# A change to a kernel

A Trainium2 kernel in Tile for eight cores. Each change is traced through the code before it is run; then its result is given, and at the end why.

## The inputs

From the reference program:

~~~python
D_MODEL = 1024
BATCH = 1
SEQ = 1024
DEPTH = 2
N_MIXERS = 2
PLE_DIM = 256
FFN_HIDDEN = ((8 * D_MODEL // 3 + 255) // 256) * 256
DA_HEADS = 8
DA_HEAD_DIM = D_MODEL // (2 * DA_HEADS)
Q_BLOCK = 128
NA_HEADS = 16
NA_HEAD_DIM = D_MODEL // NA_HEADS
GRID_W = 64
NA_KR = 8
NA_KC = 16
NORM_EPS = 1e-6
SUBLN_EPS = 1e-5
kernel_name = "hybrid_diffattn_natten_encoder"
_drawn_inputs = setup_float32
def setup_float32(seed: int = 0) -> dict:
    key = jax.random.key(0)
    ks = jax.random.split(key, 24)
    n_a = (DEPTH + 1) // 2
    n_b = DEPTH // 2
    D, F = D_MODEL, FFN_HIDDEN
    f32 = jnp.float32
    def nrm(k, shape, scale):
        return jax.random.normal(k, shape, f32) * scale
    return {
        "x": nrm(ks[0], (BATCH, SEQ, D), 1.0),
        "p": nrm(ks[1], (DEPTH, BATCH, SEQ, PLE_DIM), 1.0),
        "norm_mix": 1.0 + nrm(ks[2], (DEPTH, D), 0.05),
        "norm_ffn": 1.0 + nrm(ks[3], (DEPTH, D), 0.05),
        "norm_ple": 1.0 + nrm(ks[4], (DEPTH, D), 0.05),
        "norm_final": 1.0 + nrm(ks[5], (D,), 0.05),
        "da_w_qkv": nrm(ks[6], (n_a, D, 3 * D), D ** -0.5),
        "da_w_o": nrm(ks[7], (n_a, D, D), D ** -0.5),
        "da_lambda_q1": nrm(ks[8], (n_a, DA_HEAD_DIM), 0.1),
        "da_lambda_k1": nrm(ks[9], (n_a, DA_HEAD_DIM), 0.1),
        "da_lambda_q2": nrm(ks[10], (n_a, DA_HEAD_DIM), 0.1),
        "da_lambda_k2": nrm(ks[11], (n_a, DA_HEAD_DIM), 0.1),
        "da_subln": 1.0 + nrm(ks[12], (n_a, 2 * DA_HEAD_DIM), 0.05),
        "na_w_qkv": nrm(ks[13], (n_b, D, 3 * D), D ** -0.5),
        "na_b_qkv": nrm(ks[14], (n_b, 3 * D), 0.02),
        "na_rpb": nrm(ks[15], (n_b, NA_HEADS, 2 * NA_KR - 1, 2 * NA_KC - 1), 0.5),
        "na_w_o": nrm(ks[16], (n_b, D, D), D ** -0.5),
        "ffn_w_gate": nrm(ks[17], (DEPTH, D, F), D ** -0.5),
        "ffn_w_up": nrm(ks[18], (DEPTH, D, F), D ** -0.5),
        "ffn_w_down": nrm(ks[19], (DEPTH, F, D), F ** -0.5),
        "ple_w_proj": nrm(ks[20], (DEPTH, PLE_DIM, D), PLE_DIM ** -0.5),
        "ple_w_gate": nrm(ks[21], (DEPTH, D, D), D ** -0.5),
    }
def setup_float32(seed=0):
    import zlib
    import numpy as np
    out = dict(_drawn_inputs(seed))
    spreads = {}
    factors = {'norm_ple': 6.074, 'da_lambda_k1': 8.0, 'da_lambda_q2': 8.0, 'na_b_qkv': 4.336}
    for name, (base, spread) in spreads.items():
        noise = np.random.default_rng([zlib.crc32(name.encode()), seed]).standard_normal(out[name].shape)
        drawn = base * np.exp(spread * noise) if base else spread * noise
        out[name] = __import__('jax').numpy.asarray(drawn.astype(out[name].dtype))
    for name, factor in factors.items():
        out[name] = (out[name] * factor).astype(out[name].dtype)
    return out
def setup_inputs():
    return {k: jnp.asarray(v).astype(jnp.bfloat16) for k, v in setup_float32(0).items()}
~~~

## The kernel

This version passes the check below. Parts that the changes do not touch are left out, as marked.

~~~python
import math
from contextlib import ExitStack
import numpy as np
import ml_dtypes
import concourse.bass as bass
from concourse import mybir
from concourse.libnrt import PhysicalAddress, get_dma_mask_from_physical, logical_to_physical_core_id
BF = mybir.dt.bfloat16
F32 = mybir.dt.float32
AF = mybir.ActivationFunctionType
ALU = mybir.AluOpType
AX = mybir.AxisListType
ALL8 = ("core_a", "core_b", "hbm")
GROUPS = [list(range(8))]
D = 1024
FF = 2816
def input_shard_spec():
    return {
        "x": (None, ALL8, None),
        "p": (None, None, ALL8, None),
        "na_rpb": (None, ALL8, None, None),
    }
def _consts():
# ... lines 24 to 34 left out
    for c in range(8):
        s8 = 8.0 * 2.0 ** (-(c + 1))
        left = np.stack([-s8 * one, -s8 * one, s8 * hi, s8 * lo])
        kpos[c, 0] = 1.0
        kpos[c, 1:, 0] = left[:, None, :]
        kpos[c, 1:, 1] = -left[:, None, :]
        corr[c] = -2.0 * s8 * np.maximum(d[None, :] - d[:, None], 0)
    cols = np.arange(64)
    cs = np.clip(cols - 8, 0, 48)
    ok = (cols[None, :] >= cs[:, None]) & (cols[None, :] < cs[:, None] + 16)
    mask = np.where(ok, 0.0, -1e30).astype(np.float32)
    mask = np.concatenate([mask[::-1], mask[::-1]], 0)
# ... lines 47 to 52 left out
def kernel(tc, ins, outs):
# ... lines 54 to 61 left out
    rpb_pad = nc.dram_tensor("rpb_pad", [30, 128], BF)
    lam_init = 0.8 - 0.6 * math.exp(0.0)
    V, S, G, T, Y = nc.vector, nc.scalar, nc.gpsimd, nc.tensor, nc.sync
    x = ins["x"]
    PSUM = bass.MemoryType.PSUM
    es = ExitStack()
    ET = mybir.EngineType
    ORD = {ET.PE, ET.Activation, ET.DVE, ET.Pool, ET.SP}
    const = es.enter_context(tc.tile_pool(name="const", bufs=1))
    wpool = es.enter_context(tc.tile_pool(name="w", bufs=13))
    acts = es.enter_context(tc.tile_pool(name="acts", bufs=1))
    idf = const.tile([128, 2, 128], BF, name="idf")
    ident, flip = idf[:, 0, :], idf[:, 1, :]
    gnat = [const.tile([n, 128], BF, name=f"gnat{n}") for n in (16, 32)]
    gT = const.tile([128, 3, 2, 8], F32, name="gT")
    neghalf = const.tile([128, 2], F32, name="neghalf")
    idones = const.tile([128, 2, 128], F32, name="idones")
    G.memset(idones[:, 1, :], 1.0)
    G.memset(neghalf[:], -0.5)
    neglam = const.tile([128, 1], F32, name="neglam")
    subl = const.tile([128, 1], F32, name="subl")
    h = acts.tile([128, D], F32, name="h")
    hb = acts.tile([128, D], BF, name="hb")
    hT = acts.tile([128, 8, 128], BF, name="hT")
    xown = acts.tile([128, D], BF, name="xown")
    pps = acts.tile([128, 2, 256], BF, name="pps")
    pT = acts.tile([128, 2, 2, 128], BF, name="pT")
    pp = acts.tile([128, 2, D], BF, name="pp")
    recv = acts.tile([128, 8, 128], BF, name="recv")
    send = acts.tile([128, 8, 128], BF, name="send")
    recv2 = acts.tile([128, 8, 128], BF, name="recv2")
    send2 = acts.tile([128, 8, 128], BF, name="send2")
    aT = acts.tile([128, 22, 128], BF, name="aT")
    gfin = acts.tile([128, D], BF, name="gfin")
    wq1 = acts.tile([128, 8, 3, 128], BF, name="wq1")
    bias = acts.tile([128, 15, 64], BF, name="bias")
    bq = acts.tile([128, 3], F32, name="bq")
    bvr = acts.tile([128, 128], BF, name="bvr")
    def std(src2d):
        nk = src2d.shape[0] // 128
        def load(gate):
            t = wpool.tile([128, nk, 1024], BF, name="wt", tag="w")
            if gate is not None:
                G.tensor_copy(t[0:1, 0, 0:1], gate)
            Y.dma_start(out=t[:], in_=src2d.rearrange("(k p) c -> p k c", p=128))
            return t
        return load
    late = []
    def gu_load(layer, c):
        gsrc = ins["ffn_w_gate"][layer].rearrange("(k p) f -> p k f", p=128)
        usrc = ins["ffn_w_up"][layer].rearrange("(k p) f -> p k f", p=128)
        def load(gate):
            t = wpool.tile([128, 8, 512], BF, name="gu", tag="w")
            if gate is not None:
                G.tensor_copy(t[0:1, 0, 0:1], gate)
                G.tensor_copy(t[0:1, 0, 256:257], gate)
            Y.dma_start(out=t[:, :, 0:256], in_=gsrc[:, :, c * 256:(c + 1) * 256])
            def up(gate=None):
                if gate is not None:
                    G.tensor_copy(t[0:1, 0, 256:257], gate)
                Y.dma_start(out=t[:, :, 256:512], in_=usrc[:, :, c * 256:(c + 1) * 256])
            if (layer, c) in ((0, 6), (1, 7)):
                late.append(up)
            else:
                up()
            return t
        return load
    def wp_load(gate):
        t = wpool.tile([128, 2, 2, 1024], BF, name="wpt", tag="w")
        Y.dma_start(out=t[:], in_=ins["ple_w_proj"].rearrange("l (k p) c -> p l k c", p=128))
        return t
    plan = [wp_load]
    for layer in range(2):
        w_o = ins["da_w_o"][0] if layer == 0 else ins["na_w_o"][0]
        plan += [std(w_o[i * 512:(i + 1) * 512, :]) for i in range(2)]
        plan += [gu_load(layer, c) for c in range(11)]
        plan += [std(ins["ffn_w_down"][layer, i * 512:min(i * 512 + 512, FF), :]) for i in range(6)]
        plan += [std(ins["ple_w_gate"][layer, i * 512:(i + 1) * 512, :]) for i in range(2)]
    issued = []
    def issue_to(n, gate=None):
        while len(issued) < n:
            issued.append(plan[len(issued)](gate))
            gate = None
    def weight(i):
        issue_to(i + 1)
        return issued[i]
    def rstd(pool, ss, n, eps, tag):
        r = pool.tile([128, n], F32, name=f"rs_{tag}")
        ms = pool.tile([128, n], F32, name=f"ms_{tag}")
        G.tensor_scalar(ms[:], ss, eps, None, ALU.add)
        G.tensor_tensor(r[:], ms[:], neghalf[:, 0:n], ALU.pow)
        return r
    PIECES = [(0, 1), (1, 2), (2, 4), (4, 6), (6, 8)]
    A2A = "R P S F -> S P R F"
    def opened(dsts, n):
        stack = ExitStack()
        cc = stack.enter_context(tc.collective(replica_groups=GROUPS, shared_outs=[d[:] for d in dsts], sems=n))
        return cc, stack
    def alltoall(cc, stack, dst, src):
        cc.remote_dma_broadcast_einops(dst[:], src[:], remote_sem=cc.sems[0], rearrange=A2A)
        cc.wait_inc(cc.sems[0], 16, acquire=[dst[:]])
        stack.close()
    def at(tiles, k, pieces=None):
        for (a, b), t in zip(pieces or PIECES, tiles):
            if k < b:
                return t[:, :, k - a, :]
    def fold(w, a0, a1, layer, ks=range(8), eng=None):
        for k in ks:
            w2 = w[:, k, a0:a1, :].rearrange("p a c -> p (a c)")
            (eng or V).tensor_scalar(w2, w2, gT[:, 0, layer, k:k + 1], None, ALU.mult)
    with tc.tile_pool(name="l0", bufs=1) as l0, \
         tc.tile_pool(name="ps0", bufs=2, space=PSUM) as ps0:
        Q = l0.tile([128, 2, 1024], BF, name="Q")
        K = l0.tile([128, 2, 2, 1024], BF, name="K")
        Vt = l0.tile([128, 8, 132], BF, name="Vt")
        corr = l0.tile([128, 128], BF, name="corr")
        negm = l0.tile([128, 2, 2, 2, 66], BF, name="negm")
        G.memset(negm[:], 0.0)
        mx = l0.tile([128, 8, 2, 2], F32, name="mx")
        def unit_a(j, i):
# ... lines 182 to 184 left out
            if j == 0 and i % 3 == 2:
                sa = ps0.tile([128, 512], F32, name="sa", tag="tp", bufs=1)
            else:
                sa = ps0.tile([128, 512], F32, name="sa", tag="sa")
# ... lines 189 to 199 left out
        def row_max(j):
            V.tensor_reduce(negm[:, j % 2, :, :, 64], mx[:, 2 * j:2 * j + 2], AX.X, ALU.max, negate=True)
        def finish_a(j):
            pm = ps0.tile([128, 2, 2, 128], F32, name="pm", tag="tp", bufs=1)
            for m in range(2):
                for q2 in range(2):
                    T.matmul(pm[0:66, m, q2, :], negm[:, j % 2, q2, m, :], ident, start=True, stop=True)
            S.copy(Q[64:65, :, j * 256:(j + 1) * 256], pm[64:65].rearrange("p m a b -> p m (a b)"))
        with tc.tile_pool(name="l0a", bufs=1) as l0a:
            wq = l0a.tile([128, 8, 3, 128], BF, name="wq")
            xA = [l0a.tile([128, 8, b - a, 128], BF, name=f"xA{a}") for a, b in PIECES]
            xn = l0a.tile([128, D], BF, name="xn")
            ss = l0a.tile([128, 2], F32, name="ss")
            sub_row = l0.tile([1, 128], BF, name="sub_row")
            lam4 = l0.tile([128, 4, 64], BF, name="lam4")
            brow = l0.tile([3, 128], BF, name="brow")
            msk = l0.tile([128, 64], BF, name="msk")
            rp = l0.tile([30, 128], BF, name="rp")
            tab = l0.tile([128, 15, 64], BF, name="tab")
            wsrc = ins["da_w_qkv"][0].rearrange("(k p) c -> p k c", p=128)
            def ld_wq(j):
                q, me = (S, pid_s) if j < 2 else (Y, pid)
                q.dma_start(out=wq[:, :, j, :], in_=wsrc[:, :, bass.ds(me * 128 + j * 1024, 128)])
            with tc.manual_schedule(engines=ORD):
                cc, stack = opened(xA, 5)
                wz = l0a.tile([128, 512], BF, name="wz")
                V.memset(wz[:], 0.0)
                wm = ps0.tile([128, 512], F32, name="wm", tag="sb", bufs=3)
                def warm_x(n, w=512):
                    for i in range(n):
                        T.matmul(wm[:, 0:w], wz[:, 0:128], wz[:, 0:w], start=True, stop=True)
# ... lines 231 to 239 left out
                pid = nc.sync.partition_id()
                S.activation(xn[:, 0:512], xown[:, 0:512], AF.Square, scale=1.0 / 32, accum_out=ss[:, 0:1])
                V.scalar_tensor_tensor(xn[:, 512:1024], xown[:, 512:1024], 1.0 / 1024, xown[:, 512:1024], ALU.mult, ALU.mult,
                                       accum_out=ss[:, 1:2])
                ms = l0a.tile([128, 1], F32, name="msx")
                V.tensor_scalar(ms[:], ss[:, 1:2], ss[:, 0:1], 1e-6, ALU.add, ALU.add)
                rsx = l0a.tile([128, 1], F32, name="rsx")
                G.tensor_tensor(rsx[:], ms[:], neghalf[:, 0:1], ALU.pow)
                tpg = ps0.tile([128, 16], BF, name="tpg", tag="tp", bufs=1)
                T.transpose(tpg[:], gnat[0][:], ident[0:16, 0:16])
# ... lines 250 to 252 left out
                for i, (a, b) in enumerate(PIECES):
                    cs = slice(a * 128, b * 128)
                    V.tensor_scalar(xn[:, cs], xown[:, cs], rsx[:], None, ALU.mult)
                for i, (a, b) in enumerate(PIECES):
                    tpx = ps0.tile([128, b - a, 128], BF, name=f"tpx{i}", tag=("po", "sa", "po", "sa", "tp")[i],
# ... lines 258 to 261 left out
                    if i % 2:
                        V.tensor_copy(hT[:, a:b, :], tpx[:])
                    else:
                        S.copy(hT[:, a:b, :], tpx[:])
                    cc.remote_dma_broadcast_einops(xA[i][:], hT[:, a:b, :], remote_sem=cc.sems[i],
# ... lines 267 to 297 left out
                for n in range(2):
                    pqs[0, n] = ps0.tile([128, 512], F32, name="pq", tag="sb", bufs=3)
                for n in range(2):
                    pqs[1, n] = ps0.tile([128, 512], F32, name="pk", tag="po")
                def mm_qk(j, n, i):
                    for k in range(*PIECES[i]):
                        T.matmul(pqs[j, n][:], wq[:, k, j, :], at(xA, k)[:, n * 4:(n + 1) * 4, :],
                                 start=(k == 0), stop=(k == 7))
                def ev_q(n):
                    cs = slice(n * 512, (n + 1) * 512)
                    for m in range(2):
                        S.copy(Q[0:64, m, cs], pqs[0, n][m * 64:(m + 1) * 64, :])
                def ev_k(n):
                    cs = slice(n * 512, (n + 1) * 512)
                    for m in range(2):
                        S.copy(K[0:64, 0, m, cs], pqs[1, n][m * 64:(m + 1) * 64, :])
                def dup_k(n, m):
                    cs = slice(n * 512, (n + 1) * 512)
                    V.tensor_copy(K[0:64, 1, m, cs], K[0:64, 0, m, cs])
                pvs = {}
                def mm_v(tt):
                    n = tt // 4
                    if tt % 4 == 0:
                        pvs[n] = ps0.tile([128, 4, 128], F32, name="pv", tag="sb", bufs=3)
                    for k in range(8):
                        T.matmul(pvs[n][:, tt % 4, :], at(xA, k)[:, tt, :], wq[:, k, 2, :],
                                 start=(k == 0), stop=(k == 7))
                    if tt % 4 == 3:
                        S.copy(Vt[:, n * 4:(n + 1) * 4, 0:128], pvs[n][:])
# ... lines 327 to 364 left out
        with tc.tile_pool(name="l0p", bufs=1) as l0p, tc.tile_pool(name="l0s", bufs=3) as l0s:
            PT = [l0p.tile([128, 8, 2, 256], BF, name=f"PT{i}") for i in range(2)]
            def unit_b(j, kt):
                sb = ps0.tile([128, 2, 256], F32, name="sb", tag="sb", bufs=3)
                qa, qb = 2 * j, 2 * j + 1
                ks = slice(kt * 128, (kt + 1) * 128)
                q0 = j * 256
                for m in range(2):
                    o = sb[:, m, :]
                    KL, KR = K[0:69, 0, m, ks], K[0:69, 1, m, ks]
# ... lines 375 to 378 left out
                    elif kt == qa:
                        T.matmul(o, KL, Q[0:69, m, q0:q0 + 256], start=True, stop=False)
                        T.matmul(o[:, 0:128], corr[:], ident, start=False, stop=True)
                    else:
                        T.matmul(o[:, 0:128], KR, Q[0:69, m, q0:q0 + 128], start=True, stop=True)
                        T.matmul(o[:, 128:256], KL, Q[0:69, m, q0 + 128:q0 + 256], start=True, stop=False)
                        T.matmul(o[:, 128:256], corr[:], ident, start=False, stop=True)
                S.activation(PT[j % 2][:, kt], sb[:], AF.Exp, scale=0.125)
            pos = {}
            def av_start(j):
                for q2 in range(2):
                    if j < 3:
                        po = ps0.tile([128, 2, 132], F32, name="po", tag="po")
                        pos[j, q2] = [po[:, m, :] for m in range(2)]
                    else:
                        pos[j, q2] = [ps0.tile([128, 132], F32, name=f"po{m}", tag=("sa", "po")[q2])[:] for m in range(2)]
            def av_mm(j, q2, m, kt):
                T.matmul(pos[j, q2][m][:, 0:129], PT[j % 2][:, kt, m, q2 * 128:(q2 + 1) * 128], Vt[:, kt, 0:129],
                         start=(kt == 0), stop=(kt == 7))
            st = {}
            def fin(j, i, q2s=(0, 1)):
                late = j >= 2
                if i == 0 and q2s[0] == 0:
                    st["r"] = l0s.tile([128, 2, 2], F32, name="r")
                    st["o2"] = l0s.tile([128, 2, 128], F32, name="o2")
                    st["o1"] = l0s.tile([128, 2, 129], F32, name="o1")
                    V.memset(st["o1"][:, :, 128:129], (128 * 1e-5) ** 0.5)
                    st["oss"] = l0s.tile([128, 2], F32, name="oss")
                    st["rs"] = l0s.tile([128, 2], F32, name="rs")
                    st["on"] = l0s.tile([128, 2, 129], BF, name="on")
                r, o2, o1, oss, rs, on = (st[k] for k in ("r", "o2", "o1", "oss", "rs", "on"))
                if i == 4:
                    c = slice(q2s[0], q2s[-1] + 1)
                    G.tensor_tensor(rs[:, c], oss[:, c], neghalf[:, 0:len(q2s)], ALU.pow)
                for q2 in q2s:
                    if i == 0:
                        for m in range(2):
                            V.reciprocal(r[:, q2, m:m + 1], pos[j, q2][m][:, 128:129])
                    if i == 1 and j < 3:
                        if q2 == 0:
                            r2 = st["r2"] = l0s.tile([128, 2], F32, name="r2")
                            V.tensor_scalar(r2[:], r[:, :, 1], neglam[:], None, ALU.mult)
                        S.activation(o2[:, q2, :], pos[j, q2][1][:, 0:128], AF.Copy, scale=st["r2"][:, q2:q2 + 1])
                    elif i == 1:
                        V.tensor_scalar(o2[:, q2, :], pos[j, q2][1][:, 0:128], r[:, q2, 1:2], neglam[:], ALU.mult, ALU.mult)
                    if i == 2:
                        V.scalar_tensor_tensor(o1[:, q2, 0:128], pos[j, q2][0][:, 0:128], r[:, q2, 0:1], o2[:, q2, :], ALU.mult, ALU.add)
                    if i == 3:
                        if j == 2:
                            V.scalar_tensor_tensor(on[:, q2, :], o1[:, q2, :], 1.0 / 128, o1[:, q2, :], ALU.mult, ALU.mult,
                                                   accum_out=oss[:, q2:q2 + 1])
                        else:
                            S.activation(on[:, q2, :], o1[:, q2, :], AF.Square, scale=128 ** -0.5, accum_out=oss[:, q2:q2 + 1])
                    if i == 5:
                        V.tensor_scalar(on[:, q2, 0:128], o1[:, q2, 0:128], rs[:, q2:q2 + 1], None, ALU.mult)
                if i == 6:
                    tpo = ps0.tile([128, len(q2s), 128], BF, name="tpo", tag="tp", bufs=1)
# ... lines 436 to 438 left out
                    if late:
                        V.tensor_scalar(dst, tpo[:], subl[:], None, ALU.mult)
                    else:
                        S.activation(dst, tpo[:], AF.Copy, scale=subl[:])
            def av_tail(j, i):
                if i == 0:
                    for q2 in range(2):
                        av_mm(j, q2, 0, 7)
                for kt in range(8):
                    av_mm(j, i, 1, kt)
            def small():
                tpsb = ps0.tile([128, 64], BF, name="tpsb", tag="tp", bufs=1)
                T.transpose(tpsb[:, 16:48], gnat[1][:], ident[0:32, 0:32])
                T.transpose(tpsb[:, 0:1], sub_row[:], ident[0:1, 0:1])
                T.transpose(tpsb[:, 4:7], brow[:], ident[0:3, 0:3])
                S.copy(gT[:, 1:3].rearrange("p a l k -> p (a l k)"), tpsb[:, 16:48])
                S.activation(subl[:], tpsb[:, 0:1], AF.Copy, scale=1.0 - lam_init)
                V.tensor_copy(bq[:], tpsb[:, 4:7])
                V.tensor_scalar(bq[:, 0:1], bq[:, 0:1], 0.125, None, ALU.mult)
            def small1():
                ldot = l0.tile([128, 2, 64], F32, name="ldot")
                lsum = st["lsum"] = l0.tile([128, 2], F32, name="lsum")
                l4 = lam4[:].rearrange("p (a b) d -> p a b d", b=2)
                V.tensor_tensor(ldot[:], l4[:, :, 0, :], l4[:, :, 1, :], ALU.mult)
                V.tensor_reduce(lsum[:], ldot[:], AX.X, ALU.add)
            def small2():
                lexp = st["lexp"] = l0.tile([128, 2], F32, name="lexp")
                S.activation(lexp[:], st["lsum"][:], AF.Exp)
            def small3():
                lexp = st["lexp"]
                V.tensor_tensor(neglam[:], lexp[:, 1:2], lexp[:, 0:1], ALU.subtract)
                V.tensor_scalar(neglam[:], neglam[:], -lam_init, None, ALU.add)
            FIN = {2: (0, 1), 3: (2,), 4: (3,), 5: (4,), 6: (5,), 7: (6,)}
            def periods():
# ... lines 473 to 504 left out
            def pt_tr(l):
                tpp = ps0.tile([128, 2, 128], BF, name="tpp", tag="tp", bufs=1)
                for k in range(2):
                    T.transpose(tpp[:, k, :], pps[:, l, k * 128:(k + 1) * 128], ident)
                V.tensor_copy(pT[:, l], tpp[:])
            def pp_mm(l, n):
                ppp = ps0.tile([128, 512], F32, name="ppp", tag="sb", bufs=3)
                for k in range(2):
                    T.matmul(ppp[:], pT[:, l, k, :], wp[:, l, k, n * 512:(n + 1) * 512], start=(k == 0), stop=(k == 1))
                S.activation(pp[:, l, n * 512:(n + 1) * 512], ppp[:], AF.Copy, scale=0.5)
            def warm0(n):
                wt = ps0.tile([128, 512], F32, name="warm0", tag="sb", bufs=3)
                for i in range(n):
                    T.matmul(wt[:], ident, xown[:, 0:512], start=True, stop=True)
            wp = weight(0)
            cc, stack = opened([recv], 1)
            with tc.manual_schedule(engines=ORD):
# ... lines 522 to 556 left out
                fold(wq1, 0, 3, 1)
                V.tensor_tensor(bias[:], tab[:], msk[:].unsqueeze(1).to_broadcast([128, 15, 64]), ALU.add)
    alltoall(cc, stack, recv, send)
    with tc.manual_schedule(engines=ORD):
        late.pop()(recv[0:1, 0, 0:1])
        issue_to(12, gate=recv[0:1, 0, 0:1])
    ps = es.enter_context(tc.tile_pool(name="ps2", bufs=3, space=PSUM))
    wk = es.enter_context(tc.tile_pool(name="wk", bufs=2))
    def tr_half(src_bf, hf, gi, layer):
        tp = ps.tile([128, 4, 128], BF, name="tph", tag="tp")
        for k in range(4):
            kk = hf * 4 + k
            T.transpose(tp[:, k, :], src_bf[:, kk * 128:(kk + 1) * 128], ident)
        V.tensor_tensor(hT[:, hf * 4:(hf + 1) * 4, :], tp[:],
                        gT[:, gi, layer, hf * 4:(hf + 1) * 4].unsqueeze(2).to_broadcast([128, 4, 128]), ALU.mult)
    def warm(n):
        wt = ps.tile([128, 512], F32, name="warm", tag="tp")
        for i in range(n):
            T.matmul(wt[:], ident, xown[:, 0:512], start=True, stop=True)
    def half(n):
        return slice(n * 512, (n + 1) * 512)
    def sq_half(ss2, n, scale):
        junk = wk.tile([128, 512], BF, name="junk2")
        S.activation(junk[:], hb[:, half(n)], AF.Square, scale=scale, accum_out=ss2[:, n:n + 1])
    def rstd2(ss2, eps, tag):
        ms = wk.tile([128, 1], F32, name="ms")
        V.tensor_scalar(ms[:], ss2[:, 1:2], ss2[:, 0:1], eps, ALU.add, ALU.add)
        r = wk.tile([128, 1], F32, name=f"rs_{tag}")
        G.tensor_tensor(r[:], ms[:], neghalf[:, 0:1], ALU.pow)
        return ms, r
    def residual(lhs, nk, wts, resid, gi, layer, mid=None):
        ss2 = wk.tile([128, 2], F32, name="ss2")
        prs = [ps.tile([128, 512], F32, name="pr", tag="acc", bufs=2) for n in range(2)]
        both = nk - 6 if nk > 8 else 0
        def mm(n, k):
            T.matmul(prs[n][:], lhs(k), wts(k, half(n)), start=(k == 0), stop=(k == nk - 1))
        for k in range(both):
            for n in range(2):
                mm(n, k)
        for n in range(2):
            cut = nk - 3 if n else nk
            for k in range(both, cut):
                mm(n, k)
            if n:
                tr_half(hb, 0, gi, layer)
                for k in range(cut, nk):
                    mm(n, k)
            V.tensor_tensor(hb[:, half(n)], prs[n][:], resid[:, half(n)], ALU.add)
            sq_half(ss2, n, 1.0 / 16)
        if mid:
            mid(0)
        tr_half(hb, 1, gi, layer)
        if mid:
            mid(1)
        ms, rh = rstd2(ss2, 4e-6, "b")
        return prs, ms, rh
    def spread(rs):
        dg = wk.tile([128, 128], F32, name="dgr", bufs=1)
        V.tensor_scalar(dg[:], idones[:, 0, :], rs[:], None, ALU.mult)
        prb = ps.tile([128, 128], F32, name="prb", tag="tp")
        T.matmul(prb[:], idones[:, 1, :], dg[:], start=True, stop=True)
        return prb
    def update_h(prs, resid):
        for n in range(2):
            V.tensor_tensor(h[:, half(n)], prs[n][:], resid[:, half(n)], ALU.add)
    P1C = [(i * 256, (i + 1) * 256) for i in range(4)]
    def block_tail(layer, mixT, resid, pre, region, gather=None):
        base = 1 + 21 * layer
        wo = [weight(base + i) for i in range(2)]
        if layer:
            warm(6)
        pgs = {}
        def mm_gu(c, ks):
            gu = weight(base + 2 + c)
            if c not in pgs:
                pgs[c] = ps.tile([128, 4, 128], F32, name="pg", tag="mm")
            for b in range(4):
                for k in ks:
                    T.matmul(pgs[c][:, b, :], gu[:, k, b * 128:(b + 1) * 128], hT[:, k, :],
                             start=(k == 0 and (b == 0 or len(ks) == 8)), stop=(k == 7 and (b == 3 or len(ks) == 8)))
        def glu(c):
            pg = pgs.pop(c)
            u = wk.tile([128, 4, 128], F32, name="u")
            V.tensor_tensor(u[:], pg[:], rB[:].unsqueeze(1).to_broadcast([128, 4, 128]), ALU.mult)
            th = wk.tile([128, 2, 128], F32, name="th", bufs=1)
            S.activation(th[:], u[:, 0:2, :], AF.Tanh)
            V.scalar_tensor_tensor(th[:], th[:], 1.0, u[:, 0:2, :], ALU.add, ALU.mult)
            V.scalar_tensor_tensor(aT[:, 2 * c:2 * c + 2, :], th[:], 2.0, u[:, 2:4, :], ALU.mult, ALU.mult)
        prs, ms, rh = residual(lambda k: mixT[:, k, :], 8, lambda k, cs: wo[k // 4][:, k % 4, cs], resid, 1, layer,
                               lambda n: mm_gu(n, range(4)))
        mm_gu(0, range(4, 8))
        prb = spread(rh)
        rB = wk.tile([128, 128], F32, name="rB", bufs=1)
        V.tensor_copy(rB[:], prb[:])
        mm_gu(1, range(4, 8))
        update_h(prs, resid)
        region.close()
        glu(0)
        glu(1)
        for c in range(2, 11):
            mm_gu(c, range(8))
            glu(c)
        wd = [weight(base + 13 + i) for i in range(6)]
        hq = wk.tile([128, D], F32, name="hq", bufs=1)
        V.tensor_tensor(hq[:], h[:], pp[:, layer, :], ALU.add)
        cc = pre()
        region = ExitStack()
        region.enter_context(tc.manual_schedule(engines=ORD))
        wg = [weight(base + 19 + i) for i in range(2)]
        pzs = [ps.tile([128, 512], F32, name="pz", tag="mm") for n in range(2)]
        def mm_z(kh, ns=range(2)):
            for n in ns:
                for k in range(kh * 4, kh * 4 + 4):
                    T.matmul(pzs[n][:], hT[:, k, :], wg[k // 4][:, k % 4, half(n)], start=(k == 0), stop=(k == 7))
        prs, ms, rh = residual(lambda k: aT[:, k, :], 22, lambda k, cs: wd[k // 4][:, k % 4, cs], h, 2, layer,
                               lambda n: mm_z(0, (n,)))
        for n in range(2):
            V.tensor_tensor(hb[:, half(n)], prs[n][:], hq[:, half(n)], ALU.add)
        mm_z(1)
        ss3 = wk.tile([128, 3], F32, name="ss3")
        tz = wk.tile([128, D], BF, name="tz", bufs=1)
        gz = wk.tile([128, D], BF, name="gz", bufs=1)
        parts = P1C if layer else [(0, 128), (128, 256)] + P1C[1:]
        def gate_act(i):
            a, b = parts[i]
            n = a // 512
            S.activation(tz[:, a:b], pzs[n][:, a - n * 512:b - n * 512], AF.Tanh, scale=rh[:])
            V.tensor_tensor(gz[:, a:b], tz[:, a:b], pp[:, layer, a:b], ALU.mult)
        def gate_add(i):
            a, b = parts[i]
            V.tensor_tensor(hb[:, a:b], gz[:, a:b], hb[:, a:b], ALU.add)
        def add_ms():
            V.tensor_scalar(ms[:], ss3[:, 1:2], ss3[:, 0:1], 1e-6, ALU.add, ALU.add)
        ms = wk.tile([128, 1], F32, name="ms")
        if layer == 0:
            for i in range(5):
                gate_act(i)
                gate_add(i)
                for g in {1: (0,), 3: (1,), 4: (2, 3, 4)}.get(i, ()):
                    gather(cc[0], g)
            for n in range(2):
                V.tensor_tensor(h[:, half(n)], prs[n][:], hq[:, half(n)], ALU.add)
            def rest():
                for i in range(2):
                    S.activation(tz[:, half(i)], hb[:, half(i)], AF.Square, scale=1.0 / 32, accum_out=ss3[:, i:i + 1])
                ms2 = wk.tile([128, 1], F32, name="ms2")
                V.tensor_scalar(ms2[:], ss3[:, 1:2], ss3[:, 0:1], 1e-6, ALU.add, ALU.add)
                rs = wk.tile([128, 1], F32, name="rs_m")
                G.tensor_tensor(rs[:], ms2[:], neghalf[:, 0:1], ALU.pow)
                return rs
            def update():
                for n in range(2):
                    V.tensor_tensor(h[:, half(n)], gz[:, half(n)], h[:, half(n)], ALU.add)
            return rest, update, region, cc
        for i in (0, 1):
            gate_act(i)
        for i in (0, 1):
            gate_add(i)
        for i in (2, 3):
            gate_act(i)
        G.tensor_tensor(hg[:], hb[:, 0:512], gfin[:, 0:512], ALU.mult)
        S.activation(tz[:, 0:512], hb[:, 0:512], AF.Square, scale=1.0 / 32, accum_out=ss3[:, 0:1])
        for i in (2, 3):
            gate_add(i)
        S.activation(tz[:, 512:768], hb[:, 512:768], AF.Square, scale=1.0 / 32, accum_out=ss3[:, 1:2])
        V.scalar_tensor_tensor(tz[:, 768:1024], hb[:, 768:1024], 1.0 / 1024, hb[:, 768:1024], ALU.mult, ALU.mult,
                               accum_out=ss3[:, 2:3])
        add_ms()
        if layer == 1:
            return ms, ss3, region, cc
    with tc.tile_pool(name="l1", bufs=1) as l1, tc.tile_pool(name="l1s", bufs=5) as l1s:
        P1 = [(0, 1), (1, 2), (2, 4), (4, 6), (6, 8)]
        hA = [l1.tile([128, 8, b - a, 128], BF, name=f"hA{a}") for a, b in P1]
        rsA = l1.tile([128, 8, 129], F32, name="rsA")
        rsS = l1.tile([128, 129], F32, name="rsS")
        ones = l1.tile([128, 128], BF, name="ones")
        G.memset(ones[:], 1.0)
        region = ExitStack()
        region.enter_context(tc.manual_schedule(engines=ORD))
        def gather(cc, i):
            a, b = P1[i]
            tpx = ps.tile([128, b - a, 128], BF, name="tpx", tag="tp")
            for k in range(a, b):
                T.transpose(tpx[:, k - a, :], hb[:, k * 128:(k + 1) * 128], ident)
            S.copy(hT[:, a:b, :], tpx[:])
            cc.remote_dma_broadcast_einops(hA[i][:], hT[:, a:b, :], remote_sem=cc.sems[i],
                                           repeat="R p k t -> S p R k t")
            warm((3, 2, 1, 0, 1)[i])
        rest, update, region, (cc, stack) = block_tail(0, recv, xown, lambda: opened(hA + [rsA], 6), region, gather)
        issue_to(24)
        bflat = bias[:].rearrange("p a b -> p (a b)")
        pqs = [ps.tile([128, 512], F32, name="pq1", tag="mm") for n in range(2)]
        pks = [ps.tile([128, 512], F32, name="pk1", tag="acc", bufs=2) for n in range(2)]
        def mm_qk1(i):
            for n in range(2):
                for j, p in ((0, pqs[n]), (1, pks[n])):
                    for k in range(*P1[i]):
                        T.matmul(p[:], wq1[:, k, j, :], at(hA, k, P1)[:, n * 4:(n + 1) * 4, :], start=(k == 0), stop=(k == 7))
        if True:
            def rs_bcast():
                rs = rest()
                rhi = l1.tile([128, 2], BF, name="rhi")
                V.tensor_copy(rhi[:, 0:1], rs[:])
                V.tensor_tensor(rhi[:, 1:2], rs[:], rhi[:, 0:1], ALU.subtract)
                rhf = l1.tile([128, 2], F32, name="rhf")
                V.tensor_copy(rhf[:], rhi[:])
                dhl = l1.tile([128, 2, 128], BF, name="dhl")
                for i in range(2):
                    V.tensor_scalar(dhl[:, i, :], ident, rhf[:, i:i + 1], None, ALU.mult)
                prs = ps.tile([128, 128], F32, name="prs", tag="tp")
                for i in range(2):
                    T.matmul(prs[:], ones[:], dhl[:, i, :], start=(i == 0), stop=(i == 1))
                V.tensor_copy(rsS[:, 0:128], prs[:])
                V.tensor_copy(rsS[:, 128:129], rs[:])
                cc.remote_dma_broadcast_einops(rsA[:], rsS[:], remote_sem=cc.sems[5], repeat="R p f -> S p R f")
            cc.wait_inc(cc.sems[0], 16, acquire=[hA[0][:]])
            mm_qk1(0)
            for i in range(1, 5):
                cc.wait_inc(cc.sems[i], 16, acquire=[hA[i][:]])
                if i < 4:
                    mm_qk1(i)
                if i == 2:
                    rs_bcast()
            cc.wait_inc(cc.sems[5], 16, acquire=[rsA[:]])
            stack.close()
        update()
        QB = l1.tile([128, 16, 2, 64], BF, name="QB")
        V.memset(QB[:], 0.0)
        issue_to(32, gate=hA[4][0:1, 0, 0, 0:1])
        KT = l1.tile([128, 1024], BF, name="KT")
        mm_qk1(4)
        tqk = [wk.tile([128, D], F32, name="hq", bufs=1), l1.tile([128, 512], F32, name="tqk")]
        def views(n):
            rr = slice(n * 4, (n + 1) * 4)
            return rr, tqk[n][:, 0:512]
        def ev_tq(n):
            rr, tq = views(n)
            V.tensor_tensor(tq.rearrange("p (r t) -> p r t", t=128), pqs[n][:].rearrange("p (r t) -> p r t", t=128), rsA[:, rr, 0:128], ALU.mult)
        def ev_tk(n):
            rr, tq = views(n)
            kt = KT[:, n * 512:(n + 1) * 512].rearrange("p (r t) -> p r t", t=128)
            V.tensor_tensor(kt, pks[n][:].rearrange("p (r t) -> p r t", t=128), rsA[:, rr, 0:128], ALU.mult)
        def ev_qb(n):
            tq = tqk[n][:, 0:512]
            for hh in range(2):
                hs = slice(hh * 64, (hh + 1) * 64)
                S.activation(QB[hs, n * 8:(n + 1) * 8, hh, :], tq[hs, :].rearrange("p (a b) -> p a b", b=64),
                             AF.Identity, bias=bq[hs, 0:1], scale=0.125)
        VE = l1.tile([128, 8, 128], BF, name="VE")
        VO = l1.tile([128, 8, 128], BF, name="VO")
        pvs1 = {}
        HALVES = [(slice(0, 64), 0), (slice(64, 128), 1)]
        def make_v(tt):
            t4 = tt // 4
            if tt % 4 == 0:
                pvs1[t4] = ps.tile([128, 4, 128], F32, name="pv1", tag="tp")
            for k in range(8):
                for hs, hh in HALVES:
                    T.matmul(pvs1[t4][hs, tt % 4, :], at(hA, k, P1)[:, tt, hs], wq1[:, k, 2, :], start=(k == 0), stop=(k == 7))
        def ev_v(t4):
            t0 = t4 * 4
            ve = VE[:, t0:t0 + 4, :]
            V.tensor_tensor(ve, pvs1[t4][:], rsA[:, t0:t0 + 4, 128:129].to_broadcast([128, 4, 128]), ALU.mult)
            G.tensor_tensor(ve, ve, bvr[:].unsqueeze(1).to_broadcast([128, 4, 128]), ALU.add)
        def odd_v(t4):
            t0 = t4 * 4
            G.tensor_copy(VO[0:64, t0:t0 + 4, :], VE[64:128, t0:t0 + 4, :])
            if t4 == 0:
                G.tensor_copy(VO[64:128, 0:3, :], VE[0:64, 1:4, :])
            else:
                G.tensor_copy(VO[64:128, 3:7, :], VE[0:64, 4:8, :])
        cc, stack = opened([recv2], 1)
        s2 = send2[:].rearrange("p a b -> p (a b)")
        sps, Ps, PTs, po = {}, {}, {}, {}
        def first(r):
            return min(max(r - 4, 0), 8)
        def st_s(r):
            r0 = first(r)
            ro = (r0 - r + 7) * 64
            sp = ps.tile([128, 512], F32, name="sp", tag="mm")
            for hs, hh in HALVES:
                T.matmul(sp[hs, :], QB[:, r, hh, :], KT[:, r0 * 64:r0 * 64 + 512], start=True, stop=False)
            for hs, hh in HALVES:
                T.matmul(sp[hs, :], flip[:, hs], bflat[:, ro:ro + 512], start=False, stop=True)
            nm = l1s.tile([128, 1], F32, name="nm")
            V.tensor_reduce(nm[:], sp[:], AX.X, ALU.max, negate=True)
            nms[r], sps[r] = nm, sp
        nms = {}
        def st_e(r):
            Ps[r] = l1s.tile([128, 512], BF, name="P")
            S.activation(Ps[r][:], sps[r][:], AF.Exp, bias=nms[r][:], accum_out=sums[:, r:r + 1])
        sums = l1.tile([128, 16], F32, name="sums")
        rsum = l1.tile([128, 16], BF, name="rsum")
        GRP = [(0, 4), (4, 8), (8, 12), (12, 15), (15, 16)]
        pts = {}
        def st_t(r):
            if r == 15:
                pts[r] = [ps.tile([128, 2, 128], BF, name=f"ptp{i}", tag=t) for i, t in enumerate(("tp", "mm"))]
            else:
                p = ps.tile([128, 4, 128], BF, name="ptp", tag="tp")
                pts[r] = [p[:, 0:2, :], p[:, 2:4, :], p]
            for c in range(4):
                for hs, hh in HALVES:
                    T.transpose(pts[r][c // 2][hs, c % 2, :], Ps[r][:, c * 128 + hh * 64:c * 128 + hh * 64 + 64], ident)
        def st_c(r):
            PTs[r] = l1s.tile([128, 4, 128], BF, name="PTs", bufs=4)
            if r == 15:
                S.copy(PTs[r][:, 0:2, :], pts[r][0][:])
                V.tensor_copy(PTs[r][:, 2:4, :], pts[r][1][:])
            elif r not in (0, 3, 5, 8, 10):
                V.tensor_copy(PTs[r][:], pts[r][2][:])
            else:
                S.copy(PTs[r][:], pts[r][2][:])
        def st_av(r):
            r0 = first(r)
            g = r // 4 + r // 15
            a, b = GRP[g]
            ri, n = r - a, (b - a) * 64
            if ri == 0:
                po[g] = ps.tile([128, n], F32, name="po1", tag="acc", bufs=2)
            for hh in range(2):
                hs = slice(hh * 64, (hh + 1) * 64)
                for c in range(4):
                    vv = VE[:, r0 // 2 + c, hs] if r0 % 2 == 0 else VO[:, (r0 - 1) // 2 + c, hs]
                    T.matmul(po[g][hs, ri * 64:(ri + 1) * 64], vv, PTs[r][:, c, hs], start=(c == 0), stop=(c == 3))
            if r == b - 1:
                V.tensor_tensor(s2[:, a * 64:b * 64], po[g][:], rbs[g][:, 0:n], ALU.mult)
        rbs = {}
        def st_rb(r):
            for g, (a, b) in enumerate(GRP):
                if r == b - 1:
                    n = (b - a) * 64
                    rb = ps.tile([128, 256], F32, name="rb", tag="tp")
                    for q in range(a, b):
                        for hs, hh in HALVES:
                            T.matmul(rb[hs, (q - a) * 64:(q - a + 1) * 64], rsum[:, q:q + 1].to_broadcast([128, 64]),
                                     ident[:, hs], start=True, stop=True)
                    rbs[g] = wk.tile([128, 256], F32, name="rbs")
                    S.copy(rbs[g][:, 0:n], rb[:, 0:n])
        def st_r(r):
            for a, b in GRP:
                if r == b - 1:
                    V.reciprocal(sums[:, a:b], sums[:, a:b])
                    V.tensor_copy(rsum[:, a:b], sums[:, a:b])
        ev_tq(0)
        ev_qb(0)
        ev_tk(0)
        make_v(0)
        ev_tq(1)
        ev_tk(1)
        for i in range(20):
            if 0 <= i - 2 < 16:
                st_r(i - 2)
            if i < 16:
                st_s(i)
            for tt in ((1,), (2, 3), (4, 5), (6, 7))[i] if i < 4 else ():
                make_v(tt)
            if i == 2:
                ev_v(0)
            if i == 3:
                ev_v(1)
                ev_qb(1)
            if i in (5, 6):
                odd_v(i - 5)
            if 0 <= i - 2 < 16:
                st_t(i - 2)
                st_c(i - 2)
            if i < 16:
                st_e(i)
            if 0 <= i - 4 < 16:
                st_av(i - 4)
            if 0 <= i - 3 < 16:
                st_rb(i - 3)
        alltoall(cc, stack, recv2, send2)
        late.pop()(recv2[0:1, 0, 0:1])
        issue_to(34, gate=recv2[0:1, 0, 0:1])
    fin_p = es.enter_context(tc.tile_pool(name="fin", bufs=1))
    of = fin_p.tile([128, 4, 256], BF, name="of")
    o3 = out[0].rearrange("(r p) f -> p r f", p=128)
    oall = [fin_p.tile([128, 8, 256], BF, name=f"oall{n}") for n in range(4)]
    hg = fin_p.tile([128, 512], F32, name="hg")
    def pre1():
        for o in oall:
            G.memset(o[:], 0.0)
        return opened(oall, 4)
    ms, ss3, region, (cc, stack) = block_tail(1, recv2, h, pre1, region)
    ms2 = wk.tile([128, 1], F32, name="ms2")
    V.tensor_scalar(ms2[:], ss3[:, 2:3], ms[:], None, ALU.add)
    rs = wk.tile([128, 1], F32, name="rs_z")
    G.tensor_tensor(rs[:], ms2[:], neghalf[:, 0:1], ALU.pow)
    for i in range(2):
        S.activation(of[:, i, :], hg[:, i * 256:(i + 1) * 256], AF.Copy, scale=rs[:])
        c = slice((i + 2) * 256, (i + 3) * 256)
        V.scalar_tensor_tensor(of[:, i + 2, :], hb[:, c], rs[:], gfin[:, c], ALU.mult, ALU.mult)
    region.close()
    ORDER = (0, 2, 1, 3)
    for arm in tc.SwitchCoreId([ET.Pool], n=512):
        me = arm.logical % 8
        phys = [logical_to_physical_core_id(arm.logical - me + r, arm.node_id_4, trn_type="TRN2") for r in range(8)]
        masks = [get_dma_mask_from_physical(q, phys[0]) for q in phys]
        root = PhysicalAddress.from_phys(phys[0])
        for i in ORDER:
            cc.remote_dma(oall[i][:, me, :], of[:, i, :], remote_sem=cc.sems[i], pid=root.pnc, routing_id=root.rid,
                          dma_engine_mask=masks[me])
        if me == 0:
            for i in ORDER:
                cc.wait_inc(cc.sems[i], sum(bin(m).count("1") for m in masks), acquire=[oall[i][:]])
    stack.close()
    for i in ORDER:
        nc.sync.dma_start(out=o3[:, :, i * 256:(i + 1) * 256], in_=oall[i][:])
    es.close()
~~~

## The check

Each version is built for the chip and then run in the instruction-level simulator with its race detector on. The run must end, and the outputs must be finite and agree with the reference within bounds. A version can fail by a data race, a semaphore race, a deadlock, NaN or inf, wrong values, a read of memory that it has not written, or a refusal by the build. The simulator fills memory that was never written with NaN and refuses most reads of bytes that still belong to an earlier tile. Tile gives a tile its slot at its first write; tiles of one tag take their slots in the order in which the code first writes them, while other ready work may be reordered; a deadlock over slots is found when the kernel is built.

## Change 1, to the kernel above

~~~diff
--- before.py
+++ after.py
@@ -685,8 +685,6 @@
         def gate_add(i):
             a, b = parts[i]
             V.tensor_tensor(hb[:, a:b], gz[:, a:b], hb[:, a:b], ALU.add)
-        def add_ms():
-            V.tensor_scalar(ms[:], ss3[:, 1:2], ss3[:, 0:1], 1e-6, ALU.add, ALU.add)
         ms = wk.tile([128, 1], F32, name="ms")
         if layer == 0:
             for i in range(5):
@@ -719,9 +717,9 @@
         for i in (2, 3):
             gate_add(i)
         S.activation(tz[:, 512:768], hb[:, 512:768], AF.Square, scale=1.0 / 32, accum_out=ss3[:, 1:2])
+        V.tensor_scalar(ms[:], ss3[:, 0:1], 1e-6, None, ALU.add)
         V.scalar_tensor_tensor(tz[:, 768:1024], hb[:, 768:1024], 1.0 / 1024, hb[:, 768:1024], ALU.mult, ALU.mult,
                                accum_out=ss3[:, 2:3])
-        add_ms()
         if layer == 1:
             return ms, ss3, region, cc
     with tc.tile_pool(name="l1", bufs=1) as l1, tc.tile_pool(name="l1s", bufs=5) as l1s:
@@ -941,11 +939,13 @@
         return opened(oall, 4)
     ms, ss3, region, (cc, stack) = block_tail(1, recv2, h, pre1, region)
     ms2 = wk.tile([128, 1], F32, name="ms2")
-    V.tensor_scalar(ms2[:], ss3[:, 2:3], ms[:], None, ALU.add)
+    V.tensor_scalar(ms2[:], ss3[:, 1:2], ss3[:, 2:3], ms[:], ALU.add, ALU.add)
     rs = wk.tile([128, 1], F32, name="rs_z")
     G.tensor_tensor(rs[:], ms2[:], neghalf[:, 0:1], ALU.pow)
+    V.tensor_scalar(of[:, 0, 128:256], hg[:, 128:256], rs[:], None, ALU.mult)
     for i in range(2):
-        S.activation(of[:, i, :], hg[:, i * 256:(i + 1) * 256], AF.Copy, scale=rs[:])
+        c = slice(i * 256, (i + 1) * 128 + i * 128)
+        S.activation(of[:, i, 0:c.stop - c.start], hg[:, c], AF.Copy, scale=rs[:])
         c = slice((i + 2) * 256, (i + 3) * 256)
         V.scalar_tensor_tensor(of[:, i + 2, :], hb[:, c], rs[:], gfin[:, c], ALU.mult, ALU.mult)
     region.close()
~~~

### Trace

1. The hunks in order.
 - Hunk 1 drops the helper `add_ms` in `block_tail`. It wrote `ms` from `ss3[:, 1:2]`, `ss3[:, 0:1]` and 1e-6.
 - Hunk 2 adds `V.tensor_scalar(ms[:], ss3[:, 0:1], 1e-6, None, ALU.add)` before the vector square of columns 768:1024 and drops the `add_ms()` call.
 - Hunk 3 makes `ms2` from `ss3[:, 1:2]`, `ss3[:, 2:3]` and `ms`. It adds a VectorE write of `of[:, 0, 128:256]` from `hg[:, 128:256]`, and changes the slice used by the ScalarE write into `of[:, i, ...]`.
 - No semaphore, pool tag, PSUM bank or tile size changes.

2. Hunk 1: does any caller of `add_ms` remain? The single call stood after the `ss3[:, 2:3]` instruction and is removed in hunk 2. The layer 0 branch returns earlier and uses its own `ms2`. No name is left dangling.

3. Hunk 2: who writes `ss3[:, 0:1]` before the new read? `S.activation(tz[:, 0:512], ... accum_out=ss3[:, 0:1])` stands earlier in the code. It is a ScalarE write followed by a VectorE read, and Tile tracks the RAW pair and gives the wait; `manual_schedule` fixes order and does not remove the dependency. The tile `ms` is the one from `ms = wk.tile([128, 1], F32, name="ms")`, still held by the return statement. Its neighbours on VectorE are the `gate_add(3)` add before and the `scalar_tensor_tensor` into `ss3[:, 2:3]` after, which touch other bytes. Operands are fp32 in SBUF, one column, all starting at partition 0. This closes.

4. Hunk 3, the sum. Previously ms = s0 + s1 + 1e-6 and ms2 = s2 + ms. Now ms = s0 + 1e-6 and ms2 = (s1 + s2) + ms. The terms are the same, only rounded in another order. `ss3[:, 1:2]` is written by the ScalarE square of 512:768 and `ss3[:, 2:3]` by VectorE, both before. The two `[P, 1]` scalars `ss3[:, 2:3]` and `ms` are both fp32, so they have the same dtype, as the Trainium skill on VectorE requires of two scalars in one instruction. This closes.

5. Hunk 3, the new VectorE line. It reads `hg[:, 128:256]`, written by `G.tensor_tensor(hg[:], hb[:, 0:512], gfin[:, 0:512], ALU.mult)` over all 512 columns, and `rs`, written by the pow on GpSimd. It writes `of[:, 0, 128:256]`, 128 columns from 128. Does it overlap the ScalarE write of the loop? That depends on the slice, run next.

6. The slice `c = slice(i * 256, (i + 1) * 128 + i * 128)` by hand.
 - i = 0: start 0, stop 1·128 + 0 = 128. Width 128. ScalarE writes `of[:, 0, 0:128]` from `hg[:, 0:128]`. With step 5, block 0 is covered in full and without overlap.
 - i = 1: start 256, stop 2·128 + 1·128 = 384. Width 128. ScalarE writes `of[:, 1, 0:128]` from `hg[:, 256:384]`.
 A full second block would need stop 512; this one stops at 384.

7. Does another line write `of[:, 1, 128:256]`? The remaining writers are the `scalar_tensor_tensor` into `of[:, i + 2, :]`, which gives blocks 2 and 3, and the new VectorE line, which gives only block 0. `of` is created by `fin_p.tile([128, 4, 256], BF, name="of")`; the memset in `pre1` covers `oall`, not `of`. All uses of `of` are printed. So columns 128:256 of block 1 hold 256 bytes per partition that nothing writes under that name.

8. Are those bytes read? `cc.remote_dma(oall[i][:, me, :], of[:, i, :], ...)` runs for every i in `ORDER = (0, 2, 1, 3)` on every core, so i = 1 sends all 256 columns of `of[:, 1, :]`. The read is certain on every core. Then `o3[:, :, 256:512]` would carry it into the output.

9. What do the bytes contain? `fin_p` opens after the `l1` and `l1s` pools have closed, and is likely to be given room that such tiles held; the exact address is not printed. If they did, the bytes still belong to an earlier tile and the read is refused. If the place was never written, it is NaN fill, still a read of unwritten memory.

10. The remaining place: the later `c = slice((i + 2) * 256, (i + 3) * 256)` is reassigned after the ScalarE line, so blocks 2 and 3 keep columns 512:768 and 768:1024. The semaphores and `wait_inc` counts at the end are as before. Nothing else follows.

11. Weighing. The reordered sum and split of block 0 are sound. The certain fault is the half of block 1 that no instruction writes, read by the remote DMA of i = 1 on every schedule. It is forecast to be met first as a read of unwritten or stale bytes.

Verdict before the run: it reads memory that it has not written, or goes out of bounds (chance of passing: 2 in 100).

### Result

The version read memory that it had not written, or went out of bounds.

~~~text
concourse.bass_interp.WorkerFailure: Worker process crashed during simulation: 2 (exit code 1), 6 (exit code 1)
Worker 2 raised RuntimeError: Attempt to read data for sbuf tensor of_2523 (id: 232) accessed memory that's potentially conflicting with
- hA0_1076 (line 727, id: 98)
(The other workers' errors are in this exception's `raised`, and on stderr.)
~~~

## Trying a fix

Steps 6 to 8 found this fault. The message's `of_2523` is the tile `of`: the slice for i = 1 ends at 384, so `of[:, 1, 128:256]` is never written. The send of `of[:, i, :]` reads those columns, whose bytes still belong to the earlier tile `hA0_1076`, as step 9 expected.

~~~diff
--- before.py
+++ after.py
@@ -945,5 +945,5 @@
     V.tensor_scalar(of[:, 0, 128:256], hg[:, 128:256], rs[:], None, ALU.mult)
     for i in range(2):
-        c = slice(i * 256, (i + 1) * 128 + i * 128)
+        c = slice(i * 256, 128 + i * 384)
         S.activation(of[:, i, 0:c.stop - c.start], hg[:, c], AF.Copy, scale=rs[:])
         c = slice((i + 2) * 256, (i + 3) * 256)
~~~

The stop is now 128 for i = 0 and 512 for i = 1, so ScalarE writes columns 0:128 of block 0 and all 256 of block 1. With the VectorE line and blocks 2 and 3, every column sent is written once. No tile, count or space total changes. The regrouped fp32 sum differs only in rounding. A second fault hidden by the first is the small remaining risk. Chance of passing: 95 in 100.

The patched version passed the check.

The run confirms that a full block 1 removes the refused read and that the outputs agree within bounds; the patched version was not run on a chip. The patch cures the fault: the values now stand in the bytes that are sent. It adds no ordering and gives up no part of the change. The regrouped sum and the VectorE half of block 0 passed only together, so neither is proven alone.

## Why change 1 failed

The rule that decides the case is the check's own: most reads of bytes that still belong to an earlier tile are refused, the read by this send among them, and a new tile does not hold valid data until something writes it. Before the change, `S.activation(of[:, i, :], hg[:, i * 256:(i + 1) * 256], ...)` covered all 256 columns of each of the first two blocks. By the code a chip would be harmed, since it would send whatever lay in those bytes to `out` columns 384:512; not run.

The trace in hindsight. Steps 6 to 8 decided it, and they hold. Step 9 left two cases open, an earlier tile's bytes or NaN fill; the message settles it as the first, with a tile of the closed `l1` pool. Its "likely" about the place of `fin_p` rested on an address not printed and came out so. The patched version agrees with steps 2 to 5: the reordered sum and the VectorE half of block 0 stand in it unchanged, though no run tested either alone.

To carry over. When a tile's write is split over several instructions through a computed slice, evaluate the slice for every loop index and compare the columns written with the columns that any later instruction or DMA reads.
